# A change to a kernel

A Trainium2 kernel in raw Bass. Each change is traced through the code before it is run; then its result is given, and at the end why.

## The inputs

From the reference program:

~~~python
D_MODEL = 1024
BATCH = 1
SEQ = 256
DEPTH = 2
N_A_LAYERS = DEPTH // 2
N_B_LAYERS = DEPTH - N_A_LAYERS
N_DENSE_LAYERS = (DEPTH + 1) // 2
N_MOE_LAYERS = DEPTH // 2
SB_HEADS = 16
SB_HEAD_DIM = D_MODEL // SB_HEADS
MLA_HEADS = 16
Q_LORA_RANK = 384
KV_LORA_RANK = 256
QK_NOPE_DIM = 64
QK_ROPE_DIM = 32
V_HEAD_DIM = 64
ROPE_THETA = 10000.0
D_FF_DENSE = 2816
N_EXPERTS = 8
TOP_K = 2
D_FF_EXPERT = 3584
Q_BLOCK = 128
EXPERT_BLOCK = 128
EPS = 1e-6
kernel_name = "yoco_stickbreak_mla_moe_trunk"
_drawn_inputs = setup_inputs
def setup_inputs(seed: int = 0) -> dict:
    key = jax.random.key(seed)
    ks = iter(jax.random.split(key, 32))
    def w(shape, fan_in):
        return jax.random.normal(next(ks), shape, jnp.float32) * (fan_in ** -0.5)
    def g(shape):
        return 1.0 + 0.02 * jax.random.normal(next(ks), shape, jnp.float32)
    sb_w = SB_HEADS * SB_HEAD_DIM
    return {
        "x": jax.random.normal(next(ks), (BATCH, SEQ, D_MODEL), jnp.float32),
        "g_mix": g((DEPTH, D_MODEL)),
        "g_ffn": g((DEPTH, D_MODEL)),
        "sb_w_qkv": w((N_A_LAYERS, D_MODEL, 3 * sb_w), D_MODEL),
        "sb_w_o": w((N_A_LAYERS, sb_w, D_MODEL), sb_w),
        "kv_g_src": g((D_MODEL,)),
        "kv_w_a": w((D_MODEL, KV_LORA_RANK + QK_ROPE_DIM), D_MODEL),
        "kv_g_a": g((KV_LORA_RANK,)),
        "kv_w_b": w((KV_LORA_RANK, MLA_HEADS * (QK_NOPE_DIM + V_HEAD_DIM)), KV_LORA_RANK),
        "kv_g_k_nope": g((QK_NOPE_DIM,)),
        "kv_g_k_pe": g((QK_ROPE_DIM,)),
        "mla_w_q_a": w((N_B_LAYERS, D_MODEL, Q_LORA_RANK), D_MODEL),
        "mla_g_q_a": g((N_B_LAYERS, Q_LORA_RANK)),
        "mla_w_q_b": w((N_B_LAYERS, Q_LORA_RANK, MLA_HEADS * (QK_NOPE_DIM + QK_ROPE_DIM)), Q_LORA_RANK),
        "mla_g_q_nope": g((N_B_LAYERS, QK_NOPE_DIM)),
        "mla_g_q_pe": g((N_B_LAYERS, QK_ROPE_DIM)),
        "mla_w_o": w((N_B_LAYERS, MLA_HEADS * V_HEAD_DIM, D_MODEL), MLA_HEADS * V_HEAD_DIM),
        "ffn_w_gate": w((N_DENSE_LAYERS, D_MODEL, D_FF_DENSE), D_MODEL),
        "ffn_w_up": w((N_DENSE_LAYERS, D_MODEL, D_FF_DENSE), D_MODEL),
        "ffn_w_down": w((N_DENSE_LAYERS, D_FF_DENSE, D_MODEL), D_FF_DENSE),
        "moe_w_router": w((N_MOE_LAYERS, D_MODEL, N_EXPERTS), D_MODEL),
        "moe_b_router": 0.01 * jax.random.normal(next(ks), (N_MOE_LAYERS, N_EXPERTS), jnp.float32),
        "moe_w_gate": w((N_MOE_LAYERS, N_EXPERTS, D_MODEL, D_FF_EXPERT), D_MODEL),
        "moe_w_up": w((N_MOE_LAYERS, N_EXPERTS, D_MODEL, D_FF_EXPERT), D_MODEL),
        "moe_w_down": w((N_MOE_LAYERS, N_EXPERTS, D_FF_EXPERT, D_MODEL), D_FF_EXPERT),
    }
def setup_inputs(seed=0):
    import zlib
    import numpy as np
    out = dict(_drawn_inputs(seed))
    spreads = {}
    factors = {'kv_g_src': 8.0,
     'kv_g_a': 6.13,
     'kv_g_k_nope': 8.0,
     'kv_g_k_pe': 8.0,
     'mla_g_q_a': 6.618,
     'mla_g_q_nope': 8.0,
     'mla_g_q_pe': 8.0,
     'moe_b_router': 101.207}
    for name, (base, spread) in spreads.items():
        noise = np.random.default_rng([zlib.crc32(name.encode()), seed]).standard_normal(out[name].shape)
        drawn = base * np.exp(spread * noise) if base else spread * noise
        out[name] = __import__('jax').numpy.asarray(drawn.astype(out[name].dtype))
    for name, factor in factors.items():
        out[name] = (out[name] * factor).astype(out[name].dtype)
    return out
~~~

## The kernel

This version passes the check below. Parts that the changes do not touch are left out, as marked.

~~~python
from contextlib import ExitStack
import concourse.bass as bass
from concourse import mybir
ALL = slice(None)
F32 = mybir.dt.float32
F32R = mybir.dt.float32r
I32 = mybir.dt.int32
U32 = mybir.dt.uint32
ALU = mybir.AluOpType
ACT = mybir.ActivationFunctionType
AXX = mybir.AxisListType.X
P = 128
D = 1024
S = 256
# ... lines 15 to 20 stand in the diff
QH = 4
KH = 8
RQ = 384
RKV = 256
FD = 2816
FT = FD // P
FE = 3584
NE = 8
CH = 512
NC = FE // CH
# ... lines 31 to 38 left out
G_MIX0, G_FFN0, G_KV, G_MIX1, G_FFN1, G_KVA, G_QA, G_KN, G_QN = 0, 8, 16, 24, 32, 40, 42, 45, 46
# ... lines 40 to 43 left out
def plan(w):
# ... lines 45 to 47 left out
    for c in range(6):
        for q in range(2):
            out.append(("qkv", (4, CH), rows(w["qkv"], 4 * q, 4, c * CH, c * CH + CH)))
    for q in range(4):
        out.append(("sbo", (2, D), rows(w["sbo"], 2 * q, 2, 0, D)))
    for c in range(5):
        for m in ("gate", "up"):
            for q in range(2):
                out.append((m, (4, CH), rows(w[m], 4 * q, 4, c * CH, c * CH + CH)))
    for q in range(2):
        out.append(("tail", (4, 2, 256), [rows(w[m], 4 * q, 4, 5 * CH, FD) for m in ("gate", "up")]))
# ... lines 59 to 78 left out
def build(nc, x_d, gains_d, gpe_d, rope_d, gffn1_d, wr_d, br_d, w, eg, eu, ed, out_d):
    pre = plan(w)
    NPRE = len(pre)
    first = {}
# ... lines 83 to 87 left out
    with ExitStack() as ctx:
        base = (nc.sbuf_base + 63) // 64 * 64
        end = nc.sbuf_usable_end
        at = [base]
        def put(name, shape, dt=F32, off=None):
# ... lines 93 to 100 left out
            return nc.alloc_sbuf_tensor_at(name, shape, dt, offset=o)
        def sem(name):
            return ctx.enter_context(nc.semaphore(name))
# ... lines 104 to 108 left out
        xTh = put("xTh", [P, KD, S], F32R)
        xTl = put("xTl", [P, KD, S], F32R)
        ident = put("ident", [P, P])
        ones = put("ones", [P, P])
        before = put("before", [P, P])
        ntri = put("ntri", [P, P])
        nones = put("nones", [P, P])
# ... lines 116 to 124 left out
        one = put("one", [P, 1])
# ... lines 126 to 134 left out
        def lay(*items):
            o, got = arena, []
            for name, shape, dt in items:
                got.append(put(name, shape, dt, off=o))
                n = 4
                for s in shape[1:]:
# ... lines 141 to 149 stand in the diff
            ("kf", [P, T, HEADS, QK], F32), ("q2", [P, T, HEADS, QK], F32), ("v2", [P, T, HEADS, HD], F32),
            ("kT2", [P, HEADS, S], F32), ("qT2", [P, HEADS, S], F32))
        o = arena + 4 * (2 * T * HEADS * QK + T * HEADS * HD + HEADS * S)
        kva, qa = put("kva", [P, T, RKV + ROPE], off=o), put("qa", [P, T, RQ], off=o + 2304)
        cTh, cTl = put("cTh", [P, 2, S], F32R, off=o + 5376), put("cTl", [P, 2, S], F32R, off=o + 7424)
        aTh, aTl = put("aTh", [P, 3, S], F32R, off=o + 9472), put("aTl", [P, 3, S], F32R, off=o + 12544)
        o = arena + 4 * (2 * T * HEADS * QK + T * HEADS * HD)
        x2h, x2l = put("x2h", [P, KD, S], F32R, off=o), put("x2l", [P, KD, S], F32R, off=o + 4 * KD * S)
        mask, pm, pt, nm, sm, rc = lay(
            ("mask", [P, 384], F32), ("pm", [P, 4, 384], F32), ("pt", [P, 4, 384], F32),
            ("nm", [P, HEADS, 2], F32), ("sm", [P, HEADS, 2], F32), ("rc", [P, HEADS, 2], F32))
        (gbc, iota, onehot, ST, xgh, xgl, sl, hb, hTh, hTl, ysb, lg, mv, mi, ix, is1, is2, msk, gte, pex, ged,
         posm, cnt, rank, sel, slot, gt, ef, junk, tab) = lay(
            ("gbc", [P, D], F32), ("iota", [P, P], F32), ("onehot", [P, T, P], F32), ("ST", [P, S], F32),
            ("xgh", [P, KD, P], F32R), ("xgl", [P, KD, P], F32R), ("sl", [P, 2, CH], F32), ("hb", [P, 2, CH], F32),
            ("hTh", [P, 2, CH], F32R), ("hTl", [P, 2, CH], F32R), ("ysb", [P, D], F32),
# ... lines 166 to 170 left out
        ps = ctx.enter_context(nc.psum_tensor("ps", [P, 8, CH], F32))
        raw_landed = [sem(f"raw_landed{i}") for i in range(RAW)]
        hi_ready, lo_ready, units_used = sem("hi_ready"), sem("lo_ready"), sem("units_used")
        router_in, consts_in, ones_set, consts_ready = sem("router_in"), sem("consts_in"), sem("ones_set"), sem("consts_ready")
        x_in = [sem(f"x_in{t}") for t in range(T)]
        dve_done, act_done, pool_done = sem("dve_done"), sem("act_done"), sem("pool_done")
        sumsq_ready, squares_ready, rms_ready, xs_ready = sem("sumsq_ready"), sem("squares_ready"), sem("rms_ready"), sem("xs_ready")
# ... lines 178 to 184 stand in the diff
        silu_ready, h_ready, fTh_ready, fT_ready = (sem("silu_ready"), sem("h_ready"),
                                                              sem("fTh_ready"), sem("fT_ready"))
        low_squares, low_scaled, lowT_raw, lowTh_ready, lowT_ready = (
            sem("low_squares"), sem("low_scaled"), sem("lowT_raw"), sem("lowTh_ready"), sem("lowT_ready"))
        rope_ready, kpe_ready, v_out = sem("rope_ready"), sem("kpe_ready"), sem("v_out")
        heads_squared, k_normed, q_scaled, q_normed = sem("heads_squared"), sem("k_normed"), sem("q_scaled"), sem("q_normed")
        kqT_raw, qT_out, kT_out = sem("kqT_raw"), sem("qT_out"), sem("kT_out")
        sc_ready, max_ready, p_exp, p_ready = sem("sc_ready"), sem("max_ready"), sem("p_exp"), sem("p_ready")
        pT_raw, pT_ready, mask_ready = sem("pT_raw"), sem("pT_ready"), sem("mask_ready")
        logits_ready, wr_ready, gap_ready, gexp_ready = sem("logits_ready"), sem("wr_ready"), sem("gap_ready"), sem("gexp_ready")
        msk_ready, pos_ready, route_ready, gbc_in, iota_ready = (
            sem("msk_ready"), sem("pos_ready"), sem("route_ready"), sem("gbc_in"), sem("iota_ready"))
        onehot_ready, xgh_ready, aux_filled, aux_read = sem("onehot_ready"), sem("xgh_ready"), sem("aux_filled"), sem("aux_read")
        esilu_ready, eh_ready, ehT_raw, ehTh_ready, ehT_ready = (
            sem("esilu_ready"), sem("eh_ready"), sem("ehT_raw"), sem("ehTh_ready"), sem("ehT_ready"))
        ysb_ready, out_done = sem("ysb_ready"), sem("out_done")
# ... lines 201 to 207 left out
        def halves(u, kind=None):
            dims = pre[u][1] if kind is None else ((2, D) if kind == "down" else (4, CH))
# ... lines 210 to 213 left out
        class Units:
            def __init__(self, one_unit):
                self.n, self.one_unit = 0, one_unit
            def until(self, n):
                while self.n < min(n, NPRE):
                    self.one_unit(self.n, self.n, unit_floats(self.n))
                    self.n += 1
        block = ctx.enter_context(nc.Block())
        @block.sync
        def _(sp):
            for t in range(T):
                sp.dma_start(x[:, t, :], x_d[t * P:(t + 1) * P, :]).then_inc(x_in[t], 16)
            for dst, src in ((gains[:], gains_d), (gpe[:], gpe_d), (rope[:], rope_d.rearrange("(t p) a r -> p t a r", p=P))):
                sp.dma_start(dst, src).then_inc(consts_in, 16)
            for u, (_, dims, src) in enumerate(pre):
                if u >= RAW:
                    sp.wait_ge(lo_ready, u - RAW + 1)
                dst = shape_unit(raw[u % RAW], size(dims), *dims)
                if isinstance(src, list):
                    for m, part in enumerate(src):
                        sp.dma_start(dst[:, :, m, :], part).then_inc(raw_landed[u % RAW], 16)
                else:
                    sp.dma_start(dst, src).then_inc(raw_landed[u % RAW], 16)
            def load_item(j, e):
                for i, (kind, c, q) in enumerate(item_units):
                    s = (NPRE + i) % RAW
                    sp.wait_ge(lo_ready, j * NI + (NPRE + i - RAW + 1))
# ... lines 241 to 252 left out
            sp.wait_ge(route_ready, 1)
# ... lines 254 to 258 left out
            sp.wait_ge(aux_read, over * FILLS + (NE * FILLS + 6))
            for t in range(T):
                sp.dma_start(out_d[t * P:(t + 1) * P, :], x[:, t, :]).then_inc(out_done, 16)
            sp.wait_ge(out_done, 16 * T)
# ... lines 263 to 268 left out
        def _(act):
            for dst, src in ((wr[:], wr_d.rearrange("(k p) e -> p k e", p=P)), (br[:], br_d.partition_broadcast(P))):
                act.dma_start(dst, src).then_inc(router_in, 16)
            def round_unit(u, n, floats, j=None):
# ... lines 273 to 277 left out
                act.activation(hi[n % HI][:, 0:floats], raw[n % RAW][:, 0:floats], ACT.Copy).then_inc(hi_ready, 1)
            units = Units(round_unit)
            def mean_squares(n):
                for t in range(T):
# ... lines 282 to 287 left out
                    act.activation(xs[:, t, :], x[:, t, :], ACT.Square, scale=D ** -0.5,
                                   accum_out=ss[:, t:t + 1]).then_inc(squares_ready, 1)
                    act.wait_ge(squares_ready, k + 1)
                    act.activation(rt[:, t:t + 1], ss[:, t:t + 1], ACT.Sqrt, bias=eps[:]).then_inc(norm_root, 1)
            def norm_transposed(n, g):
                dst = x2h if n == 3 else xTh
                for b in range(4):
                    if n != 3:
                        act.wait_ge(xT_raw, turned(n, b + 1))
                    else:
                        act.wait_ge(xT_ready, 4 * 2 + b + 1)
                    if n:
                        act.wait_ge(units_used, norm_after[n])
                    for k in (2 * b, 2 * b + 1):
                        got = act.activation(dst[:, k, :], ps[:, 4 + b, (k % 2) * S:(k % 2 + 1) * S], ACT.Copy,
                                             scale=gains[:, g + k:g + k + 1])
                    got.then_inc(xTh_ready, 1)
# ... lines 305 to 311 stand in the diff
                act.wait_ge(units_used, first["qkv"] + 2 * c + 2)
                b = 4 * (c % 2)
                if c < 4:
                    dst = (qT if c < 2 else kT)[:, 4 * (c % 2):4 * (c % 2) + 4, :]
# ... lines 316 to 344 stand in the diff
                last = first["gate"] + 4 * c + (3 if c < 5 else 1)
                units.until(last + 4)
                act.wait_ge(units_used, last + 1)
                if c:
                    act.wait_ge(h_ready, c)
                b = 4 * (c % 2)
                act.activation(sg[:, 0:nt, :], ps[:, b:b + nt, 0:S], ACT.Silu).then_inc(silu_ready, 1)
                act.wait_ge(h_ready, c + 1)
# ... lines 353 to 360 stand in the diff
                for bank, cols, col, place in parts:
                    n = cols.stop - cols.start
                    act.activation(sq[:, place:place + n], ps[:, bank, cols], ACT.Square, scale=n ** -0.5,
                                   accum_out=ss[:, col:col + 1]).then_inc(low_squares, 1)
                act.wait_ge(low_squares, done + len(parts))
                a, b = parts[0][2], parts[-1][2] + 1
                act.activation(rt[:, a:b], ss[:, a:b], ACT.Sqrt, bias=eps[:]).then_inc(rms_ready, 1)
            def low_hi(k_tiles, dst, g, bank, n):
                act.wait_ge(lowT_raw, n)
                for k in range(k_tiles):
                    got = act.activation(dst[:, k, :], ps[:, bank + k // 2, (k % 2) * S:(k % 2 + 1) * S], ACT.Copy,
                                         scale=gains[:, g + k:g + k + 1])
# ... lines 373 to 375 left out
            def heads_root(i, parts):
                act.wait_ge(sumsq_ready, i + 1)
                for a, b, dim in parts:
                    got = act.activation(hr[:, i, a:b], hs[:, i, a:b], ACT.Sqrt, bias=eps[:], scale=1.0 / dim)
                got.then_inc(rms_ready, 1)
            units.until(first["kva"] + 4)
            act.wait_ge(units_used, first["kva"] + 2)
            low_roots(0, [(0, slice(0, RKV), 2, 0), (1, slice(0, RKV), 3, RKV),
                          (0, slice(RKV, RKV + ROPE), 4, 2 * RKV), (1, slice(RKV, RKV + ROPE), 5, 2 * RKV + ROPE)])
            units.until(first["kva"] + 5)
            low_hi(2, cTh, G_KVA, 0, 1)
            units.until(first["qa"] + 4)
            act.wait_ge(units_used, first["qa"] + 2)
            low_roots(4, [(2, slice(0, RQ), 6, D), (3, slice(0, RQ), 7, D + RQ)])
            units.until(first["qa"] + 5)
            low_hi(3, aTh, G_QA, 2, 2)
            for q in range(2):
# ... lines 393 to 395 left out
                heads_square(q, heads[:, :, :, 0:HD], 4 * 4 * HD)
                for n in range(2):
                    hh = slice(KH * q + 4 * n, KH * q + 4 * n + 4)
                    got = act.activation(v2[:, :, hh, :], heads[:, 2 * n:2 * n + 2, :, HD:2 * HD], ACT.Copy)
                got.then_inc(v_out, 1)
                heads_root(q, [(0, 16, HD)])
                units.until(first["kvb"] + q + 4)
            def k_out(g):
                act.wait_ge(kqT_raw, g + 1)
                act.activation(kT2[0:QK, 2 * g:2 * g + 2, :], ps[0:QK, g % 4, :].rearrange("p (h s) -> p h s", h=2),
                               ACT.Copy, scale=gains[0:QK, G_KN:G_KN + 1]).then_inc(kT_out, 1)
# ... lines 407 to 421 left out
            def pt_part(h):
                act.wait_ge(pT_raw, h + 1)
                act.activation(pt[:, h % 4, :], ps[:, 6 + h % 2, 0:384], ACT.Copy).then_inc(pT_ready, 1)
# ... lines 425 to 436 left out
            act.activation(pex[:], ged[:, :, 0], ACT.Exp).then_inc(gexp_ready, 1)
            act.wait_ge(route_ready, 1)
            items = act.value_load(tab[0:1, 0:1], min_val=NE, max_val=ITEMS)
            def gather_hi(half, fill, n, j):
                act.wait_ge(aux_filled, fill)
                if n is not None:
                    act.wait_ge(units_used, n)
                act.activation(xgh[:, 4 * half:4 * half + 4, :], ps[:, 7, :].rearrange("p (k s) -> p k s", s=P),
                               ACT.Copy).then_inc(xgh_ready, 1)
            def take_y(n):
                act.wait_ge(units_used, n)
                act.activation(ysb[:], ps[:, 4:6, :].rearrange("p b n -> p (b n)"), ACT.Copy).then_inc(ysb_ready, 1)
            for half in range(2):
                gather_hi(half, half + 1, None, None)
            with act.Fori(0, items) as j:
                done = [0]
# ... lines 453 to 456 left out
                def h_hi(c):
                    act.wait_ge(ehT_raw, j * NC + (c + 1))
                    act.activation(hTh[:, c % 2, :], ps[:, 6, :], ACT.Copy).then_inc(ehTh_ready, 1)
# ... lines 460 to 475 left out
        def _(dve):
            steps = [0]
            def after(ins):
                steps[0] += 1
                ins.then_inc(dve_done, 1)
                dve.wait_ge(dve_done, steps[0])
# ... lines 482 to 485 left out
            units = Units(subtract_unit)
            def normalise(n):
                for t in range(T):
                    dve.wait_ge(norm_root, T * (n - (n > 2)) + t + 1)
                    after(dve.reciprocal(rs[:, t:t + 1], rt[:, t:t + 1]))
                    dve.tensor_scalar(xs[:, t, :], x[:, t, :], rs[:, t:t + 1], None, ALU.mult).then_inc(xs_ready, 1)
            def norm_transposed(n, g):
                h, l = (x2h, x2l) if n == 3 else (xTh, xTl)
                for b in range(4):
                    dve.wait_ge(xTh_ready, 4 * n + b + 1)
                    for k in (2 * b, 2 * b + 1):
                        got = dve.scalar_tensor_tensor(
                            out=l[:, k, :], in0=ps[:, 4 + b, (k % 2) * S:(k % 2 + 1) * S], scalar=gains[:, g + k:g + k + 1],
                            in1=h[:, k, :].bitcast(F32), op0=ALU.mult, op1=ALU.subtract)
                    got.then_inc(xT_ready, 1)
            def add_projection(n, name, count):
                for t in range(T):
                    if t == 0:
                        dve.wait_ge(row0_ready, n + 1)
                    else:
                        dve.wait_ge(units_used, first[name] + count)
# ... lines 507 to 513 stand in the diff
                units.until(2 * c + 5)
            dve.wait_ge(router_in, 16 * 2)
# ... lines 516 to 538 stand in the diff
                last = first["gate"] + 4 * c + (3 if c < 5 else 1)
                units.until(last + 4)
                dve.wait_ge(silu_ready, c + 1)
                if c:
                    dve.wait_ge(fT_ready, c)
                b = 4 * (c % 2)
                dve.tensor_tensor(hm[:, 0:nt, :], sg[:, 0:nt, :], ps[:, b:b + nt, S:2 * S], ALU.mult).then_inc(h_ready, 1)
                dve.wait_ge(fTh_ready, c + 1)
                dve.tensor_tensor(fTl[:, 4 * c:4 * c + nt, :], hm[:, 0:nt, :], fTh[:, 4 * c:4 * c + nt, :].bitcast(F32),
                                  ALU.subtract).then_inc(fT_ready, 1)
# ... lines 549 to 556 stand in the diff
                dve.wait_ge(rms_ready, n)
                after(dve.reciprocal(rs[:, a:b], rt[:, a:b]))
            def low_lo(k_tiles, h, l, g, bank, n):
                dve.wait_ge(lowTh_ready, n)
                for k in range(k_tiles):
                    got = dve.scalar_tensor_tensor(out=l[:, k, :], in0=ps[:, bank + k // 2, (k % 2) * S:(k % 2 + 1) * S],
                                                   scalar=gains[:, g + k:g + k + 1], in1=h[:, k, :].bitcast(F32),
                                                   op0=ALU.mult, op1=ALU.subtract)
                got.then_inc(lowT_ready, 1)
            def heads_reciprocal(i):
                dve.wait_ge(rms_ready, 3 + i)
                after(dve.reciprocal(hi_[:, i, :], hr[:, i, :]))
            units.until(first["kva"] + 4)
            low_reciprocal(2, 6, 1)
            for t in range(T):
                dve.tensor_scalar(kva[:, t, 0:RKV], ps[:, t, 0:RKV], rs[:, 2 + t:3 + t], None, ALU.mult)
                dve.tensor_scalar(kva[:, t, RKV:RKV + ROPE], ps[:, t, RKV:RKV + ROPE], rs[:, 4 + t:5 + t], None,
                                  ALU.mult).then_inc(low_scaled, 1)
            units.until(first["kva"] + 5)
            low_lo(2, cTh, cTl, G_KVA, 0, 1)
            units.until(first["qa"] + 4)
            low_reciprocal(6, 8, 2)
            for t in range(T):
                dve.tensor_scalar(qa[:, t, :], ps[:, 2 + t, 0:RQ], rs[:, 6 + t:7 + t], None, ALU.mult).then_inc(low_scaled, 1)
            units.until(first["qa"] + 5)
            low_lo(3, aTh, aTl, G_QA, 2, 2)
            for q in range(2):
                b = 4 if q == 0 else 0
                dve.wait_ge(heads_squared, q + 1)
                dve.tensor_reduce(hs[:, q, :], sq[:, q * D:q * D + 16 * HD].rearrange("p (h d) -> p h d", d=HD), AXX,
                                  ALU.add).then_inc(sumsq_ready, 1)
                heads_reciprocal(q)
                heads = ps[:, b:b + 4, :].rearrange("p b (h d) -> p b h d", h=4)
                for n in range(2):
                    got = dve.tensor_tensor(
                        kf[:, :, KH * q + 4 * n:KH * q + 4 * n + 4, 0:HD], heads[:, 2 * n:2 * n + 2, :, 0:HD],
                        hi_[:, q, 8 * n:8 * n + 8].rearrange("p (t h) -> p t h", t=T).unsqueeze(3).to_broadcast([P, T, 4, HD]),
                        ALU.mult)
                got.then_inc(k_normed, 1)
                units.until(first["kvb"] + q + 4)
            for q in range(HEADS // QH):
# ... lines 598 to 602 left out
                dve.tensor_reduce(hs[:, i, 8:16], squares[:, :, HD:QK], AXX, ALU.add).then_inc(sumsq_ready, 1)
# ... lines 604 to 613 left out
            for g in range(8):
                dve.wait_ge(kqT_raw, 8 + g + 1)
                dve.tensor_scalar(qT2[0:QK, 2 * g:2 * g + 2, :],
                                  ps[0:QK, 4 + g % 4, :].rearrange("p (h s) -> p h s", h=2),
                                  gains[0:QK, G_QN:G_QN + 1], None, ALU.mult).then_inc(qT_out, 1)
# ... lines 619 to 625 left out
            def share_part(h):
                dve.wait_ge(p_exp, 2 * h + 2)
                after(dve.reciprocal(rc[:, h, :], sm[:, h, :]))
                dve.tensor_scalar(pm[:, h % 4, 0:P], pm[:, h % 4, 0:P], rc[:, h, 0:1], None, ALU.mult).then_inc(p_ready, 1)
                dve.tensor_scalar(pm[:, h % 4, P:384], pm[:, h % 4, P:384], rc[:, h, 1:2], None,
                                  ALU.mult).then_inc(p_ready, 1)
# ... lines 632 to 658 left out
            dve.tensor_tensor(msk[:], is1[:], is2[:], ALU.add).then_inc(msk_ready, 1)
# ... lines 660 to 703 left out
            def gather_lo(half, ready, fill):
                dve.wait_ge(xgh_ready, ready)
                dve.tensor_tensor(xgl[:, 4 * half:4 * half + 4, :], ps[:, 7, :].rearrange("p (k s) -> p k s", s=P),
                                  xgh[:, 4 * half:4 * half + 4, :].bitcast(F32), ALU.subtract).then_inc(aux_read, 1)
            def add_back(n, fill, col):
                t, half = n // 2, n % 2
                dve.wait_ge(aux_filled, fill)
                xo = x[:, t, half * CH:(half + 1) * CH]
                dve.scalar_tensor_tensor(out=xo, in0=ps[:, 7, :], scalar=gt[:, t, col], in1=xo,
                                         op0=ALU.mult, op1=ALU.add).then_inc(aux_read, 1)
# ... lines 714 to 716 left out
            with dve.Fori(0, items) as j:
                done = [0]
# ... lines 719 to 726 left out
                for c in range(NC):
# ... lines 728 to 740 left out
                    dve.tensor_tensor(hb[:, c % 2, :], sl[:, c % 2, :], ps[:, 2 * (c % 2) + 1, :], ALU.mult).then_inc(eh_ready, 1)
# ... lines 742 to 750 left out
        def _(pool):
            for tile, value in ((ident, 0.0), (ones, 1.0), (before, 1.0), (ntri, -1.0), (nones, -1.0), (eps, EPS), (one, 1.0)):
                pool.memset(tile[:], value).then_inc(ones_set, 1)
            pool.wait_ge(ones_set, 7)
            pool.affine_select(out=ident[:], in_=ident[:], compare_op=ALU.not_equal, fill=1.0, base=0,
                               pattern=[[-1, P]], channel_multiplier=1)
            pool.affine_select(out=before[:], in_=before[:], compare_op=ALU.is_gt, fill=0.0, base=0,
                               pattern=[[1, P]], channel_multiplier=-1)
            pool.iota(iota8[:], pattern=[[1, NE]], base=0, channel_multiplier=0, allow_small_or_imprecise_dtypes=True)
            pool.affine_select(out=ntri[:], in_=ntri[:], compare_op=ALU.is_ge, fill=0.0, base=0,
                               pattern=[[-1, P]], channel_multiplier=1).then_inc(consts_ready, 1)
            steps = [0]
            def after(ins):
                steps[0] += 1
                ins.then_inc(pool_done, 1)
                pool.wait_ge(pool_done, steps[0])
            pool.wait_ge(consts_in, 16 * 3)
            half = ROPE // 2
            for m in range(2):
                for t in range(T):
                    pool.tensor_tensor(ropeg[:, m, t, 0, :], rope[:, t, 0, :], gpe[:, m, :], ALU.mult)
                    pool.tensor_tensor(ropeg[:, m, t, 1, 0:half], rope[:, t, 1, 0:half], gpe[:, m, half:ROPE], ALU.mult)
                    got = pool.tensor_tensor(ropeg[:, m, t, 1, half:ROPE], rope[:, t, 1, half:ROPE], gpe[:, m, 0:half], ALU.mult)
            got.then_inc(rope_ready, 1)
            def rotate(v, other, m):
                n = v.shape[2]
                def factor(which, a, b):
                    return ropeg[:, m, :, which, a:b].unsqueeze(2).to_broadcast([P, T, n, b - a])
                pool.tensor_tensor(other[:, :, :, 0:half], v[:, :, :, half:ROPE], factor(1, 0, half), ALU.mult)
# ... lines 780 to 796 stand in the diff
            after(rotate(kpe, swapped[:, :, 0:1, :], 0))
            pool.tensor_copy(kf[:, :, :, HD:QK], kpe.to_broadcast([P, T, HEADS, ROPE])).then_inc(kpe_ready, 1)
            for q in range(HEADS // QH):
                pool.wait_ge(q_scaled, 2 * q + 1)
                if q:
                    pool.wait_ge(q_normed, q)
                rotate(q2[:, :, QH * q:QH * q + QH, HD:QK], swapped[:], 1).then_inc(q_normed, 1)
            pool.wait_ge(kqT_raw, 16)
            after(pool.memset(mask[:], 0.0))
            v = mask[:].rearrange("p (b n) -> p b n", b=3)[:, 0:3:2, :]
            pool.affine_select(out=v, in_=v, compare_op=ALU.is_ge, fill=NEG, base=0,
                               pattern=[[0, 2], [-1, P]], channel_multiplier=1).then_inc(mask_ready, 1)
            pool.wait_ge(x_added, 3 * T)
            pool.iota(iota[:], pattern=[[1, P]], base=0, channel_multiplier=0,
                      allow_small_or_imprecise_dtypes=True).then_inc(iota_ready, 1)
        @block.tensor
        def _(pe):
            def three(out, a, b, start, stop):
                pe.matmul(out, a[0], b[0], start=start, stop=False, skip_group_check=True)
                pe.matmul(out, a[0], b[1], start=False, stop=False, skip_group_check=True)
                return pe.matmul(out, a[1], b[0], start=False, stop=stop, skip_group_check=True)
# ... lines 818 to 830 left out
            def projection(name, a_h, a_l, tiles, wait_rows):
                def product(k, kk, t, wh, wl):
                    for half in range(2):
                        got = three(ps[:, 2 * t + half, :], both(a_h, a_l, ALL, k, slice(t * P, t * P + P)),
                                    both(wh, wl, ALL, kk, slice(half * CH, half * CH + CH)), k == 0, k == tiles - 1)
# ... lines 836 to 852 left out
            for c in range(6):
                b = 4 * (c % 2)
                if c >= 2:
                    pe.wait_ge(qkv_out, c - 1)
                for q in range(2):
                    wh, wl = split(first["qkv"] + 2 * c + q)
                    pe.wait_ge(xT_ready, 2 * q + 2)
                    for m in range(4 if c < 4 else T):
                        for kk in range(4):
                            k = 4 * q + kk
                            if c < 4:
                                got = three(ps[:, b + m, 0:S], both(wh, wl, ALL, kk, slice(m * P, m * P + P)),
                                            both(xTh, xTl, ALL, k, slice(0, S)), k == 0, k == 7)
                            else:
# ... lines 867 to 903 stand in the diff
                b = 4 * (c % 2)
                if c >= 2:
                    pe.wait_ge(h_ready, c - 1)
                u0 = first["gate"] + 4 * c
                if c < 5:
                    for n in range(2):
                        for q in range(2):
                            wh, wl = split(u0 + 2 * n + q)
                            pe.wait_ge(xT_ready, 4 + 2 * q + 2)
                            for m in range(4):
                                for kk in range(4):
                                    k = 4 * q + kk
                                    got = three(ps[:, b + m, n * S:(n + 1) * S], both(wh, wl, ALL, kk, slice(m * P, m * P + P)),
                                                both(xTh, xTl, ALL, k, slice(0, S)), k == 0 and n == 0, k == 7)
                            got.then_inc(units_used, 1)
                else:
                    for q in range(2):
                        wh, wl = split(u0 + q)
                        for m in range(2):
                            for kk in range(4):
                                for n in range(2):
                                    k = 4 * q + kk
                                    got = three(ps[:, b + m, n * S:(n + 1) * S], both(wh, wl, ALL, kk, n, slice(m * P, m * P + P)),
                                                both(xTh, xTl, ALL, k, slice(0, S)), k == 0 and n == 0, k == 7)
# ... lines 928 to 931 left out
            def low(u, q, cols, a_h, a_l, bank, norm):
                wh, wl = split(u + q)
                pe.wait_ge(xT_ready, 4 * norm + 2 * q + 2)
                for t in range(T):
                    for kk in range(4):
                        k = 4 * q + kk
                        got = three(ps[:, bank + t, 0:cols], both(a_h, a_l, ALL, k, slice(t * P, t * P + P)),
                                    both(wh, wl, ALL, kk, slice(0, cols)), k == 0, k == 7)
                got.then_inc(units_used, 1)
            def low_transposed(src, tiles, scaled, bank):
                pe.wait_ge(low_scaled, scaled)
                for k in range(tiles):
                    for t in range(T):
                        o = (k % 2) * S + t * P
                        got = pe.transpose(ps[:, bank + k // 2, o:o + P], src[:, t, k * P:(k + 1) * P], ident[:])
                got.then_inc(lowT_raw, 1)
            def kv_heads(q, bank, between=None):
# ... lines 949 to 1005 left out
            def score_part(h):
                if h >= 4:
                    pe.wait_ge(max_ready, h - 3)
                pe.matmul(ps[:, h % 4, 0:P], qT2[0:QK, h, 0:P], kT2[0:QK, h, 0:P], start=True, stop=True, skip_group_check=True)
                pe.matmul(ps[:, h % 4, P:384], qT2[0:QK, h, P:S], kT2[0:QK, h, :], start=True, stop=True,
                          skip_group_check=True).then_inc(sc_ready, 1)
            def turn_part(h):
                pe.wait_ge(p_ready, 2 * h + 2)
                if h >= 2:
                    pe.wait_ge(pT_ready, h - 1)
                for b in range(3):
                    got = pe.transpose(ps[:, 6 + h % 2, b * P:(b + 1) * P], pm[:, h % 4, b * P:(b + 1) * P], ident[:])
                got.then_inc(pT_raw, 1)
            for i in range(HEADS + 3):
                if i < HEADS:
                    score_part(i)
# ... lines 1022 to 1028 stand in the diff
            pe.wait_ge(wr_ready, 2)
            for t in range(T):
                for k in range(KD):
                    got = three(ps[:, 0, t * NE:(t + 1) * NE], both(xTh, xTl, ALL, k, slice(t * P, t * P + P)),
                                both(wrh, wrl, ALL, k), k == 0, k == KD - 1)
            got.then_inc(logits_ready, 1)
# ... lines 1035 to 1042 left out
            def gather(half, fill, onehots):
                if fill is not None:
                    pe.wait_ge(aux_read, fill)
# ... lines 1046 to 1052 left out
            def back(n, fill, ys):
                t, half = n // 2, n % 2
                pe.wait_ge(aux_read, fill)
                pe.wait_ge(ysb_ready, ys)
                pe.matmul(ps[:, 7, :], ST[:, t * P:(t + 1) * P], ysb[:, half * CH:(half + 1) * CH],
# ... lines 1058 to 1060 left out
            with pe.Fori(0, items) as j:
                pe.wait_ge(aux_read, j * FILLS + 2)
                done = [0]
                def item_split(kind):
                    n = NPRE + done[0]
                    done[0] += 1
                    pe.wait_ge(lo_ready, j * NI + (n + 1))
                    return halves(n, kind)
                def hidden(c, n):
                    for q in range(2):
                        wh, wl = item_split("gate")
# ... lines 1072 to 1152 left out
~~~

## The check

Each version is built for the chip and then run in the instruction-level simulator with its race detector on. The run must end, and the outputs must be finite and agree with the reference within bounds. A version can fail by a data race, a semaphore race, a deadlock, NaN or inf, wrong values, a read of memory that it has not written, or a refusal by the build. The simulator fills memory that was never written with NaN and refuses most reads of bytes that still belong to an earlier tile.

## Change 1, to the kernel above

~~~diff
--- before.py
+++ after.py
@@ -15,6 +15,8 @@
 T = S // P
 KD = D // P
 HEADS = 16
+GH = 4
+GROUPS = HEADS // GH
 HD = 64
 ROPE = 32
 QK = HD + ROPE
@@ -141,9 +143,10 @@
                     n *= s
                 o += (n + 31) // 32 * 32
             return got
-        qT, kT, v1, ab, ln_, spb, att = lay(
+        qT, kT, v1, lnp, spb, att = lay(
             ("qT", [P, KD, S], F32), ("kT", [P, KD, S], F32), ("v1", [P, T, D], F32),
-            ("ab", [P, 4, 384], F32), ("ln", [P, 4, 384], F32), ("spb", [P, 4, 384], F32), ("att", [P, 4, 384], F32))
+            ("lnp", [P, 2, 3, CH], F32), ("spb", [P, 2, 3, CH], F32), ("att", [P, 2, 3, CH], F32))
+        PARTS = (2, 0, 1)
         fTh, fTl, sg, hm = lay(("fTh", [P, FT, S], F32R), ("fTl", [P, FT, S], F32R),
                                ("sg", [P, 4, S], F32), ("hm", [P, 4, S], F32))
         kf, q2, v2, kT2, qT2 = lay(
@@ -178,7 +181,7 @@
         row0_ready, norm_root = sem("row0_ready"), sem("norm_root")
         xT_raw, xTh_ready, xT_ready = sem("xT_raw"), sem("xTh_ready"), sem("xT_ready")
         qkv_out = sem("qkv_out")
-        z_ready, lnp_ready, sp_ready = sem("z_ready"), sem("lnp_ready"), sem("sp_ready")
+        z_ready, negabs_ready, lnp_ready, sp_ready = sem("z_ready"), sem("negabs_ready"), sem("lnp_ready"), sem("sp_ready")
         spm_ready, expo_ready, att_exp, att_ready = sem("spm_ready"), sem("expo_ready"), sem("att_exp"), sem("att_ready")
         oT_raw, oTh_ready, oT_ready = sem("oT_raw"), sem("oTh_ready"), sem("oT_ready")
         x_added = sem("x_added")
@@ -305,7 +308,7 @@
             act.wait_ge(consts_ready, 1)
             mean_squares(0)
             act.wait_ge(consts_in, 16 * 3)
-            units.until(3)
+            units.until(1)
             norm_transposed(0, G_MIX0)
             for c in range(6):
                 units.until(2 * c + 5)
@@ -316,29 +319,36 @@
                     act.activation(dst, ps[:, b:b + 4, 0:S], ACT.Copy, scale=HD ** -0.5 if c < 2 else 1.0).then_inc(qkv_out, 1)
                 else:
                     act.activation(v1[:, :, (c - 4) * CH:(c - 3) * CH], ps[:, b:b + T, :], ACT.Copy).then_inc(qkv_out, 1)
-            def log_part(h):
-                act.wait_ge(z_ready, h + 1)
-                act.activation(ab[:, h % 4, :], ps[:, h % 4, 0:384], ACT.Abs).then_inc(act_done, 1)
-                act.wait_ge(act_done, 2 * h + 1)
-                act.activation(ln_[:, h % 4, :], ab[:, h % 4, :], ACT.Exp, scale=-1.0).then_inc(act_done, 1)
-                act.wait_ge(act_done, 2 * h + 2)
-                act.activation(ln_[:, h % 4, :], ln_[:, h % 4, :], ACT.Ln, bias=one[:]).then_inc(lnp_ready, 1)
-            def att_part(h):
-                act.wait_ge(expo_ready, h + 1)
-                act.activation(att[:, h % 4, :], ps[:, h % 4, 0:384], ACT.Exp).then_inc(att_exp, 1)
+            def exp_part(g):
+                for i, b in enumerate(PARTS):
+                    act.wait_ge(negabs_ready, 3 * g + i + 1)
+                    act.activation(lnp[:, g % 2, b, :], lnp[:, g % 2, b, :], ACT.Exp).then_inc(act_done, 1)
+            def log_part(g):
+                for i, b in enumerate(PARTS):
+                    act.wait_ge(act_done, 3 * g + i + 1)
+                    act.activation(lnp[:, g % 2, b, :], lnp[:, g % 2, b, :], ACT.Ln, bias=one[:]).then_inc(lnp_ready, 1)
+            def att_part(g):
+                for i, b in enumerate(PARTS):
+                    act.wait_ge(expo_ready, 3 * g + i + 1)
+                    act.activation(att[:, g % 2, b, :], ps[:, 3 * (g % 2) + b, :], ACT.Exp).then_inc(att_exp, 1)
             def head_out(layer, p):
                 act.wait_ge(oT_raw, 8 * layer + p + 1)
-                act.activation(xTh[:, p, :], ps[:, 4 + p % 2, 0:S], ACT.Copy).then_inc(oTh_ready, 1)
-            for i in range(HEADS + 4):
-                if i < HEADS:
-                    log_part(i)
-                if 2 <= i < HEADS + 2:
-                    att_part(i - 2)
-                if i >= 5 and i % 2 == 1:
-                    head_out(0, (i - 5) // 2)
+                act.activation(xTh[:, p, :], ps[:, (6, 4)[layer] + p % 2, 0:S], ACT.Copy).then_inc(oTh_ready, 1)
+            def group_out(g):
+                for p in range(GH // 2):
+                    head_out(0, g * GH // 2 + p)
+            for g in range(GROUPS + 1):
+                if g < GROUPS:
+                    exp_part(g)
+                if g:
+                    att_part(g - 1)
+                if g < GROUPS:
+                    log_part(g)
+                if g >= 2:
+                    group_out(g - 2)
+            group_out(GROUPS - 1)
             units.until(first["gate"] + 2)
             mean_squares(1)
-            units.until(first["gate"] + 3)
             norm_transposed(1, G_FFN0)
             for c in range(6):
                 nt = 4 if c < 5 else 2
@@ -353,8 +363,8 @@
                 act.activation(fTh[:, 4 * c:4 * c + nt, :], hm[:, 0:nt, :], ACT.Copy).then_inc(fTh_ready, 1)
             units.until(first["down"] + 11 + 2)
             mean_squares(2)
+            norm_transposed(2, G_KV)
             units.until(first["down"] + 11 + 3)
-            norm_transposed(2, G_KV)
             norm_transposed(3, G_MIX1)
             sq = xs[:].rearrange("p t d -> p (t d)")
             def low_roots(done, parts):
@@ -507,7 +517,7 @@
                     dve.tensor_tensor(x[:, t, :], x[:, t, :], ps[:, 2 * t:2 * t + 2, :].rearrange("p b n -> p (b n)"),
                                       ALU.add).then_inc(x_added, 1)
             normalise(0)
-            units.until(3)
+            units.until(1)
             dve.wait_ge(consts_in, 16 * 3)
             norm_transposed(0, G_MIX0)
             for c in range(6):
@@ -516,23 +526,38 @@
             dve.tensor_copy(wrh[:], wr[:]).then_inc(wr_ready, 1)
             dve.wait_ge(wr_ready, 1)
             dve.tensor_tensor(wrl[:], wr[:], wrh[:].bitcast(F32), ALU.subtract).then_inc(wr_ready, 1)
-            def softplus_part(h):
-                dve.wait_ge(lnp_ready, h + 1)
-                dve.scalar_tensor_tensor(out=spb[:, h % 4, :], in0=ps[:, h % 4, 0:384], scalar=0.0, in1=ln_[:, h % 4, :],
-                                         op0=ALU.max, op1=ALU.add).then_inc(sp_ready, 1)
+            def split_scores(g):
+                dve.wait_ge(z_ready, 2 * g + 2)
+                for b in PARTS:
+                    got = dve.tensor_scalar(spb[:, g % 2, b, :], ps[:, 3 * (g % 2) + b, :], 0.0, None, ALU.max)
+                after(got)
+                for b in PARTS:
+                    dve.scalar_tensor_tensor(out=lnp[:, g % 2, b, :], in0=spb[:, g % 2, b, :], scalar=-2.0,
+                                             in1=ps[:, 3 * (g % 2) + b, :], op0=ALU.mult, op1=ALU.add).then_inc(negabs_ready, 1)
+            def softplus_part(g):
+                for i, b in enumerate(PARTS):
+                    dve.wait_ge(lnp_ready, 3 * g + i + 1)
+                    dve.tensor_tensor(spb[:, g % 2, b, :], spb[:, g % 2, b, :], lnp[:, g % 2, b, :], ALU.add).then_inc(sp_ready, 1)
             def head_out(layer, p):
                 dve.wait_ge(oTh_ready, 8 * layer + p + 1)
-                dve.tensor_tensor(xTl[:, p, :], ps[:, 4 + p % 2, 0:S], xTh[:, p, :].bitcast(F32),
+                dve.tensor_tensor(xTl[:, p, :], ps[:, (6, 4)[layer] + p % 2, 0:S], xTh[:, p, :].bitcast(F32),
                                   ALU.subtract).then_inc(oT_ready, 1)
-            for i in range(HEADS + 4):
-                if i < HEADS:
-                    softplus_part(i)
-                if i >= 5 and i % 2 == 1:
-                    head_out(0, (i - 5) // 2)
+            def group_out(g):
+                for p in range(GH // 2):
+                    head_out(0, g * GH // 2 + p)
+            split_scores(0)
+            split_scores(1)
+            for g in range(GROUPS):
+                softplus_part(g)
+                if 2 <= g + 1 < GROUPS:
+                    split_scores(g + 1)
+                if g >= 2:
+                    group_out(g - 2)
+            group_out(GROUPS - 2)
+            group_out(GROUPS - 1)
             units.until(first["gate"] + 2)
             add_projection(0, "sbo", 4)
             normalise(1)
-            units.until(first["gate"] + 3)
             norm_transposed(1, G_FFN0)
             for c in range(6):
                 nt = 4 if c < 5 else 2
@@ -549,8 +574,8 @@
             units.until(first["down"] + 11 + 2)
             add_projection(1, "down", 11)
             normalise(2)
+            norm_transposed(2, G_KV)
             units.until(first["down"] + 11 + 3)
-            norm_transposed(2, G_KV)
             norm_transposed(3, G_MIX1)
             sq = xs[:].rearrange("p t d -> p (t d)")
             def low_reciprocal(a, b, n):
@@ -780,17 +805,15 @@
                 after(pool.tensor_tensor(other[:, :, :, half:ROPE], v[:, :, :, 0:half], factor(1, half, ROPE), ALU.mult))
                 after(pool.tensor_tensor(v, v, factor(0, 0, ROPE), ALU.mult))
                 return pool.tensor_tensor(v, v, other, ALU.add)
-            def diagonal(tile):
-                v = tile.rearrange("p (b n) -> p b n", b=3)[:, 0:3:2, :]
-                return pool.affine_select(out=v, in_=v, compare_op=ALU.is_gt, fill=0.0, base=0,
-                                          pattern=[[0, 2], [1, P]], channel_multiplier=-1)
-            for i in range(HEADS + 2):
-                if i < HEADS:
-                    pool.wait_ge(sp_ready, i + 1)
-                    diagonal(spb[:, i % 4, :]).then_inc(spm_ready, 1)
-                if i >= 2:
-                    pool.wait_ge(att_exp, i - 1)
-                    diagonal(att[:, (i - 2) % 4, :]).then_inc(att_ready, 1)
+            def diagonal(tile, part, done):
+                v = tile[:, part, :].rearrange("p (h n) -> p h n", h=GH if part == 2 else 2)[:, :, 0:P]
+                pool.affine_select(out=v, in_=v, compare_op=ALU.is_gt, fill=0.0, base=0,
+                                   pattern=[[0, v.shape[1]], [1, P]], channel_multiplier=-1).then_inc(done, 1)
+            for g in range(GROUPS):
+                for source, tile, done in ((sp_ready, spb, spm_ready), (att_exp, att, att_ready)):
+                    for i, b in enumerate(PARTS):
+                        pool.wait_ge(source, 3 * g + i + 1)
+                        diagonal(tile[:, g % 2], b, done)
             pool.wait_ge(rope_ready, 1)
             pool.wait_ge(low_scaled, 2)
             kpe = kva[:, :, RKV:RKV + ROPE].unsqueeze(2)
@@ -867,37 +890,60 @@
                                 got = three(ps[:, b + m, :], both(xTh, xTl, ALL, k, slice(m * P, m * P + P)),
                                             both(wh, wl, ALL, kk, slice(0, CH)), k == 0, k == 7)
                     got.then_inc(units_used, 1)
-            pe.wait_ge(qkv_out, 6)
-            def z_part(h):
-                if h >= 4:
-                    pe.wait_ge(att_exp, h - 3)
-                r = slice(HD * (h % 2), HD * (h % 2) + HD)
-                pe.matmul(ps[:, h % 4, 0:S], kT[r, h // 2, 0:P], qT[r, h // 2, :], start=True, stop=False, skip_group_check=True)
-                pe.matmul(ps[:, h % 4, S:384], kT[r, h // 2, P:S], qT[r, h // 2, P:S], start=False, stop=False,
-                          skip_group_check=True).then_inc(z_ready, 1)
-            def sum_part(h):
-                pe.wait_ge(spm_ready, h + 1)
-                sp0, sp1 = spb[:, h % 4, 0:S], spb[:, h % 4, S:384]
-                pe.matmul(ps[:, h % 4, 0:S], ntri[:], sp0, start=False, stop=False, skip_group_check=True)
-                pe.matmul(ps[:, h % 4, P:S], nones[:], sp1, start=False, stop=False, skip_group_check=True)
-                pe.matmul(ps[:, h % 4, S:384], ntri[:], sp1, start=False, stop=True, skip_group_check=True).then_inc(expo_ready, 1)
-            def v_part(layer, h, values, probs, ready):
-                p, r = h // 2, slice(HD * (h % 2), HD * (h % 2) + HD)
-                pe.wait_ge(ready, h + 1)
+            def z_part(g):
+                if g < 2:
+                    pe.wait_ge(qkv_out, 5 + g)
+                else:
+                    pe.wait_ge(att_exp, 3 * (g - 1))
+                b = 3 * (g % 2)
+                for parity in range(2):
+                    r = slice(HD * parity, HD * parity + HD)
+                    for j in range(2):
+                        pair = GH // 2 * g + j
+                        pe.matmul(ps[:, b + parity, j * S:(j + 1) * S], kT[r, pair, 0:P], qT[r, pair, :],
+                                  start=j == 0, stop=False, skip_group_check=True)
+                    if parity:
+                        pe.wait_ge(z_ready, 2 * g + 1)
+                    for j in range(2):
+                        pair = GH // 2 * g + j
+                        got = pe.matmul(ps[:, b + 2, (2 * parity + j) * P:(2 * parity + j + 1) * P], kT[r, pair, P:S],
+                                        qT[r, pair, P:S], start=parity == 0 and j == 0, stop=False, skip_group_check=True)
+                    got.then_inc(z_ready, 1)
+            def sum_part(g):
+                b = 3 * (g % 2)
+                sp = spb[:, g % 2]
+                pe.wait_ge(spm_ready, 3 * g + 1)
+                pe.matmul(ps[:, b + 2, :], ntri[:], sp[:, 2, :], start=False, stop=True, skip_group_check=True).then_inc(expo_ready, 1)
+                for i in range(2):
+                    pe.matmul(ps[:, b + i, :].rearrange("p (h n) -> p h n", h=2)[:, :, P:S], nones[:],
+                              sp[:, 2, i * S:(i + 1) * S].rearrange("p (h n) -> p h n", h=2),
+                              start=False, stop=False, skip_group_check=True)
+                    pe.wait_ge(spm_ready, 3 * g + 2 + i)
+                    pe.matmul(ps[:, b + i, :], ntri[:], sp[:, i, :], start=False, stop=True,
+                              skip_group_check=True).then_inc(expo_ready, 1)
+            def v_part(layer, h, values, probs0, probs1):
+                p, r, bank = h // 2, slice(HD * (h % 2), HD * (h % 2) + HD), (6, 4)[layer] + (h // 2) % 2
                 if h % 2 == 0 and p >= 2:
                     pe.wait_ge(oT_ready, 8 * layer + p - 1)
-                pe.matmul(ps[r, 4 + p % 2, 0:S], values(0, h), probs[:, h % 4, 0:S], start=True, stop=False, skip_group_check=True)
-                got = pe.matmul(ps[r, 4 + p % 2, P:S], values(1, h), probs[:, h % 4, S:384], start=False, stop=True,
-                                skip_group_check=True)
+                pe.matmul(ps[r, bank, 0:S], values(0, h), probs0, start=True, stop=False, skip_group_check=True)
+                got = pe.matmul(ps[r, bank, P:S], values(1, h), probs1, start=False, stop=True, skip_group_check=True)
                 if h % 2:
                     got.then_inc(oT_raw, 1)
-            for i in range(HEADS + 3):
-                if i < HEADS:
-                    z_part(i)
-                if 2 <= i < HEADS + 2:
-                    sum_part(i - 2)
-                if i >= 3:
-                    v_part(0, i - 3, lambda t, h: v1[:, t, h * HD:(h + 1) * HD], att, att_ready)
+            def values_part(g):
+                for i in range(GH):
+                    pe.wait_ge(att_ready, 3 * g + 2 + i % 2)
+                    place = 2 * (i % 2) + i // 2
+                    v_part(0, GH * g + i, lambda t, h: v1[:, t, h * HD:(h + 1) * HD],
+                           att[:, g % 2, i % 2, (i // 2) * S:(i // 2 + 1) * S], att[:, g % 2, 2, place * P:(place + 1) * P])
+            z_part(0)
+            z_part(1)
+            for g in range(GROUPS):
+                sum_part(g)
+                if g:
+                    values_part(g - 1)
+                if g + 2 < GROUPS:
+                    z_part(g + 2)
+            values_part(GROUPS - 1)
             projection("sbo", xTh, xTl, KD, lambda k: pe.wait_ge(oT_ready, k + 1))
             transpose_x(1)
             for c in range(6):
@@ -1022,7 +1068,9 @@
                 if 2 <= i < HEADS + 2:
                     turn_part(i - 2)
                 if i >= 3:
-                    v_part(1, i - 3, lambda t, h: v2[:, t, h, :], pt, pT_ready)
+                    h = i - 3
+                    pe.wait_ge(pT_ready, h + 1)
+                    v_part(1, h, lambda t, h: v2[:, t, h, :], pt[:, h % 4, 0:S], pt[:, h % 4, S:384])
             projection("mlo", xTh, xTl, KD, lambda k: pe.wait_ge(oT_ready, 8 + k + 1))
             transpose_x(4)
             pe.wait_ge(xT_ready, 20)
~~~

### Trace

1. Hunks in order:
   - Constants GH=4 and GROUPS=4.
   - Arena: `ab`/`ln_` go. `lnp`, `spb` and `att` become [P,2,3,CH]. PARTS=(2,0,1).
   - New semaphore `negabs_ready`.
   - ACT and DVE: `units.until(3)` becomes `until(1)`; the until(gate+3) is dropped; norm 2 moves ahead of until(down+14).
   - ACT: exp/log/att per group, `head_out` banks (6,4)[layer].
   - DVE: `split_scores`, a new `softplus_part`, grouped `head_out`.
   - Pool: `diagonal` per part.
   - PE: z, sum and values per group of four heads on banks 0-2 or 3-5, outputs on banks 6/7. Layer 1 passes pt slices and waits `pT_ready` itself.

2. Space. The layout is qT 8192 + kT 8192 + v1 8192 + 3*12288 = 61440 bytes. The kf..qT2 layout in the same arena is 12288+12288+8192+16384+16384 = 65536, so the new layout stays below a size that already fits. Later overlays include `fTl` over v1/lnp/spb and `hm` at 49152 over att. They are written after ACT has passed `oT_raw` 8 and DVE `oTh_ready` 8, both behind the last PE read. No overlap in time.

3. Head layout. Is the head placed the same way in every stage? In z, pair=2g+j and partition half=parity, so head=4g+2j+parity and i=2j+parity. Keys 0-127 go to bank b+parity at j*256, keys 128-255 to bank b+2 at (2*parity+j)*128. `values_part` reads `att[..., i % 2, (i // 2) * S...]` and `place = 2*(i%2)+i//2`. For g=1, i=2, head 6 has pair 3, parity 0, j=1: part 0 columns 256-511 and part 2 columns 128-255. This agrees.

4. PSUM bits in z. Bank b+parity: j=0 has start and j=1 does not, so j=1 finds cleared bits and overwrites. Bank b+2: start only at parity 0, j=0; the other three go to disjoint columns and overwrite. All 512 columns of the three banks are written before DVE reads them. The sum matmuls have start=False and add onto set bits, because M=128 sets every quadrant.

5. Row tiles. Parity 0 uses rows 0-63 and parity 1 rows 64-127, and the Trainium skill's PSUM page says different row tiles must not write one bank at once. Bank b+2 takes both. `pe.wait_ge(z_ready, 2 * g + 1)` stands before parity 1's writes there and is met by parity 0's last matmul, which carries the increment itself. Banks b and b+1 each see one parity. z(1) follows z(0) on banks 3-5, so nothing is shared. The later full-row sums wait on `spm_ready`, which lies behind `z_ready` 2g+2.

6. Start of attention. z(0) waits `qkv_out` 5: qT and kT are out (4), and bank 0/1's c=4 is out (5). c=5 sits in banks 4,5, still being evacuated, while z(0) writes 0-2. z(1) waits 6, then writes 3-5. v1 is complete at 6, before values(0).

7. Arithmetic. spb=max(z,0); lnp=-2*spb+z=-|z|; exp, then ln(1+.); the sum is softplus. `after(got)` fences spb before its second use. Only in1 is PSUM, so one PSUM input. In ACT, each Ln waits `act_done` 3g+i+1. For g=0 that is 1,2,3 and for g=3 it is 10,11,12, with three Exp increments per group ahead. If unprinted lines used `act_done` with an old offset of 32 this would matter; no printed line does.

8. Could sum_part write a bank DVE still reads? `spm_ready` 3g+1 needs `sp_ready` 3g+1, which needs `lnp_ready` 3g+1. ACT issues that Ln only after exp_part has waited `negabs_ready` 3g+3, the last score read. So all three banks are free. ACT's att read of b+2 follows `expo_ready` 3g+1 while PE moves to b, another bank.

9. Sum operands. Nones reads sp part 2 columns i*256..+255, the two heads of parity i, and writes columns 128-255 and 384-511 of bank b+i, shape [P,2,128] on both sides. ntri then adds part i after `spm_ready` 3g+2+i. This matches the removed formula per head. Moving width is at most 512, one bank.

10. Diagonal. Part 2: h=4, n=128, all columns. Parts 0,1: h=2, n=256, columns 0-127. The pattern [[0,4 or 2],[1,P]] with is_gt keeps query > key, as the removed function did. Pool increments per part in PARTS order, matching the PE's and ACT's counts.

11. Slot reuse.
    - split(2) writes spb[0] after `z_ready` 6; PE issued z(2) after sum(0), and the PE page gives matmuls completing in program order. lnp[0] was last read by DVE's own softplus(0), whose `sp_ready` Pool awaits before the `spm_ready` that sum(0) waits for, so `z_ready` 6 covers that read too.
    - att_part(2) writes att[0] after `expo_ready` 7; PE order is sum1, values0, z3, sum2, so values0 is finished.
    - z(2) waits `att_exp` 3 and z(3) waits 6, the last readers of their banks.

12. Deadlock walk.
    - PE: z0 z1 sum0 z2 sum1 val0 z3 sum2 val1 sum3 val2 val3.
    - ACT: exp0 log0 exp1 att0 log1 exp2 att1 log2 out0 exp3 att2 log3 out1 att3 out2 out3.
    - DVE: split0 split1 soft0 soft1 split2 soft2 split3 out0 soft3 out1 out2 out3.
    - Pool: sp0 att0 sp1 att1 and so on.

    The tight points are these. exp2 needs split2, which needs z2, which needs att0: ahead on ACT. split3 needs z3, which needs att1 and val0: att1 needs only sum1. val1 waits `oT_ready` 1, from DVE out0 after split3: z3 precedes val1. sp3 on Pool follows att2, which needs sum2, before val1. att3 needs sum3, and sum3 follows val1, whose outputs were cleared by out0. val3 waits `oT_ready` 5 and 6, from out2, fed by val2. No cycle.

13. Output banks. c=3 was the last user of 6,7, and `qkv_out` covers it. Pair p waits `oT_ready` p-1 before reusing its bank, and DVE reads after ACT. Different heads use different column quadrants, so start clears only its own. The sbo projection on banks 0-3 follows values(3), which waited `att_ready` 12, thus every att read. transpose_x on banks 4-7 follows `oT_ready` 8.

14. Unit order. After until(1), PE's first unit is available; c=0 then calls until(5) on both engines. Norm 1 and norm 2 now run before one later unit is rounded. Both engines change alike, and the preceding projections need only units below gate and below down+11. The values of `norm_after` and HI are left out; a need for the postponed unit is not shown. The next `until(last + 4)` catches up after norm 1, and `units.until(first["down"] + 11 + 3)` after norm 2.

15. Layer 1. `pe.wait_ge(pT_ready, h + 1)` precedes v_part, banks remain 4+p%2, slices 0:S and S:384 unchanged.

16. Weighing: no fault is found in the printed lines. The riskiest new access is the two-row-tile write into bank b+2, closed by `pe.wait_ge(z_ready, 2 * g + 1)`. What remains is unprinted use of `act_done` or `norm_after`. The forecast is a pass.

Verdict before the run: it passes the check (chance of passing: 87 in 100).

### Result

The version passed the check.

## Why change 1 passed

A near version failed with a data race:

~~~text
PsumBankConflict: PSUM bank conflict (core 0): PE WRITE(ps) and the earlier PE WRITE(ps) both use PSUM bank 0, partitions 0-31, and nothing orders them: the earlier instruction is PE instruction #497 and engine PE is only synchronized with PE instructions through #448. PSUM collision: two Tensor Engine matmuls from different row tiles (stationary operands at SBUF partitions 0 and 64, tiling mode 64x128) write the same PSUM bank quadrant (partitions 0-127 and 0-127) without ordering. The PE array runs different row tiles of one tiling mode concurrently; on trn2 this is NRT error 1004 (PSUM_COLLISION) at 4 or more fp32 columns per matmul and silently wrong sums at 1-2 columns.
[cut]
~~~

From that version to this one:

~~~diff
--- before.py
+++ after.py
@@ -528,5 +528,5 @@
             dve.tensor_tensor(wrl[:], wr[:], wrh[:].bitcast(F32), ALU.subtract).then_inc(wr_ready, 1)
             def split_scores(g):
-                dve.wait_ge(z_ready, g + 1)
+                dve.wait_ge(z_ready, 2 * g + 2)
                 for b in PARTS:
                     got = dve.tensor_scalar(spb[:, g % 2, b, :], ps[:, 3 * (g % 2) + b, :], 0.0, None, ALU.max)
@@ -897,12 +897,17 @@
                     pe.wait_ge(att_exp, 3 * (g - 1))
                 b = 3 * (g % 2)
-                for i in range(GH):
-                    h = GH * g + i
-                    r = slice(HD * (h % 2), HD * (h % 2) + HD)
-                    pe.matmul(ps[:, b + i // 2, (i % 2) * S:(i % 2 + 1) * S], kT[r, h // 2, 0:P], qT[r, h // 2, :],
-                              start=i % 2 == 0, stop=False, skip_group_check=True)
-                    got = pe.matmul(ps[:, b + 2, i * P:(i + 1) * P], kT[r, h // 2, P:S], qT[r, h // 2, P:S],
-                                    start=i == 0, stop=False, skip_group_check=True)
-                got.then_inc(z_ready, 1)
+                for parity in range(2):
+                    r = slice(HD * parity, HD * parity + HD)
+                    for j in range(2):
+                        pair = GH // 2 * g + j
+                        pe.matmul(ps[:, b + parity, j * S:(j + 1) * S], kT[r, pair, 0:P], qT[r, pair, :],
+                                  start=j == 0, stop=False, skip_group_check=True)
+                    if parity:
+                        pe.wait_ge(z_ready, 2 * g + 1)
+                    for j in range(2):
+                        pair = GH // 2 * g + j
+                        got = pe.matmul(ps[:, b + 2, (2 * parity + j) * P:(2 * parity + j + 1) * P], kT[r, pair, P:S],
+                                        qT[r, pair, P:S], start=parity == 0 and j == 0, stop=False, skip_group_check=True)
+                    got.then_inc(z_ready, 1)
             def sum_part(g):
                 b = 3 * (g % 2)
@@ -927,7 +932,8 @@
             def values_part(g):
                 for i in range(GH):
-                    pe.wait_ge(att_ready, 3 * g + 2 + i // 2)
+                    pe.wait_ge(att_ready, 3 * g + 2 + i % 2)
+                    place = 2 * (i % 2) + i // 2
                     v_part(0, GH * g + i, lambda t, h: v1[:, t, h * HD:(h + 1) * HD],
-                           att[:, g % 2, i // 2, (i % 2) * S:(i % 2 + 1) * S], att[:, g % 2, 2, i * P:(i + 1) * P])
+                           att[:, g % 2, i % 2, (i // 2) * S:(i // 2 + 1) * S], att[:, g % 2, 2, place * P:(place + 1) * P])
             z_part(0)
             z_part(1)
~~~

The easiest break is in `z_part`: `r = slice(HD * parity, HD * parity + HD)` puts the stationary `kT` at partitions 0 or 64, so a group uses two row tiles. The PSUM page says different row tiles may not write one bank × quadrant at the same time, and software must order them.

Two things keep this version right. `ps[:, b + parity, ...]` gives each of the first two banks a single row tile. Bank `b + 2` still takes both, and there `pe.wait_ge(z_ready, 2 * g + 1)` holds the parity 1 writes until parity 0's last matmul, which carries the increment, has completed.

The near version wrote `ps[:, b + i // 2, ...]` while `r` followed `h % 2`. Heads 0 and 1 therefore both wrote bank 0 from partitions 0 and 64, with no wait between them. The message names bank 0, stationary partitions 0 and 64, and mode 64x128. The pair is likely two such adjacent heads.

The same loop also mixed both parities in bank `b + 2`. The printed part of the message does not report that collision; it names only bank 0. `split_scores` waiting for `2 * g + 2`, and `values_part` using `i % 2` and `place`, follow the new count and layout.

On a chip. No chip run of this version is shown, and a pass in the simulator leaves that open.

The trace in hindsight. The forecast was right. Step 5 decided it: it named both row tiles in bank `b + 2` and the wait that orders them, and found one parity in each of banks `b` and `b + 1`. Step 3 recounts correctly: head 6 sits in part 0 columns 256-511 and part 2 columns 128-255. The engine orders in step 12 match the loops. Step 14 rested on left-out lines (`norm_after`, `HI`), and step 7 left open unprinted uses of `act_done`; the pass settles both for the simulator.

To carry over. When K=64 matmuls of one tiling mode at partitions 0 and 64 are packed into shared PSUM banks, list the row tiles writing each bank × quadrant and require either one row tile per bank × quadrant or a completion wait or an explicit drain between them.
